# A change to a kernel

A Trainium2 kernel in raw Bass. Each change is traced through the code before it is run; then its result is given, and at the end why.

## The inputs

From the reference program:

~~~python
D_MODEL = 1024
BATCH = 1
SEQ = 256
DEPTH = 2
CHUNK = 64
N_MIXERS = 2
LRU_WIDTH = D_MODEL
LRU_BLOCKS = 8
LRU_BLOCK = LRU_WIDTH // LRU_BLOCKS
CONV_WIDTH = 4
LRU_C = 8.0
FOX_HEADS = 16
FOX_HEAD_DIM = D_MODEL // FOX_HEADS
Q_BLOCK = 2 * CHUNK
D_FF = 7 * D_MODEL // 2
N_EXPERTS = 8
TOP_K = 2
RMS_EPS = 1e-6
N_LRU = (DEPTH + 1) // 2
N_FOX = DEPTH // 2
N_DENSE = (DEPTH + 1) // 2
N_MOE = DEPTH // 2
kernel_name = "hybrid_rglru_fox_moe_trunk"
_drawn_inputs = setup_inputs
def setup_inputs(seed: int = 0) -> dict:
    key = jax.random.key(seed)
    ks = jax.random.split(key, 24)
    f32 = jnp.float32
    nrm = lambda k, shape, s: jax.random.normal(k, shape, f32) * s
    D = D_MODEL
    u = jax.random.uniform(ks[8], (N_LRU, LRU_WIDTH), f32, minval=0.9, maxval=0.999)
    a0 = u ** (1.0 / LRU_C)
    log_lambda = jnp.log(a0) - jnp.log1p(-a0)
    return {
        "x": nrm(ks[0], (BATCH, SEQ, D), 1.0),
        "norm_mix": 1.0 + nrm(ks[1], (DEPTH, D), 0.01),
        "norm_ffn": 1.0 + nrm(ks[2], (DEPTH, D), 0.01),
        "lru_w_in": nrm(ks[3], (N_LRU, D, 2 * LRU_WIDTH), D ** -0.5),
        "lru_conv_w": nrm(ks[4], (N_LRU, CONV_WIDTH, LRU_WIDTH), CONV_WIDTH ** -0.5),
        "lru_conv_b": nrm(ks[5], (N_LRU, LRU_WIDTH), 0.01),
        "lru_w_a": nrm(ks[6], (N_LRU, LRU_BLOCKS, LRU_BLOCK, LRU_BLOCK), LRU_BLOCK ** -0.5),
        "lru_b_a": nrm(ks[7], (N_LRU, LRU_WIDTH), 0.01),
        "lru_w_x": nrm(ks[9], (N_LRU, LRU_BLOCKS, LRU_BLOCK, LRU_BLOCK), LRU_BLOCK ** -0.5),
        "lru_b_x": nrm(ks[10], (N_LRU, LRU_WIDTH), 0.01),
        "lru_log_lambda": log_lambda,
        "lru_w_out": nrm(ks[11], (N_LRU, LRU_WIDTH, D), LRU_WIDTH ** -0.5),
        "fox_w_in": nrm(ks[12], (N_FOX, D, 4 * D + FOX_HEADS), D ** -0.5),
        "fox_b_f": jax.random.uniform(ks[13], (N_FOX, FOX_HEADS), f32, minval=1.0, maxval=6.0),
        "fox_q_gain": 1.0 + nrm(ks[14], (N_FOX, FOX_HEAD_DIM), 0.01),
        "fox_k_gain": 1.0 + nrm(ks[15], (N_FOX, FOX_HEAD_DIM), 0.01),
        "fox_w_out": nrm(ks[16], (N_FOX, D, D), D ** -0.5),
        "ffn_w_gate": nrm(ks[17], (N_DENSE, D, D_FF), D ** -0.5),
        "ffn_w_up": nrm(ks[18], (N_DENSE, D, D_FF), D ** -0.5),
        "ffn_w_down": nrm(ks[19], (N_DENSE, D_FF, D), D_FF ** -0.5),
        "moe_router": nrm(ks[20], (N_MOE, D, N_EXPERTS), D ** -0.5),
        "moe_w_gate": nrm(ks[21], (N_MOE, N_EXPERTS, D, D_FF), D ** -0.5),
        "moe_w_up": nrm(ks[22], (N_MOE, N_EXPERTS, D, D_FF), D ** -0.5),
        "moe_w_down": nrm(ks[23], (N_MOE, N_EXPERTS, D_FF, D), D_FF ** -0.5),
    }
def setup_inputs(seed=0):
    import zlib
    import numpy as np
    out = dict(_drawn_inputs(seed))
    spreads = {}
    factors = {'lru_b_a': 8.0, 'lru_b_x': 4.031, 'fox_q_gain': 4.012, 'fox_k_gain': 4.042}
    for name, (base, spread) in spreads.items():
        noise = np.random.default_rng([zlib.crc32(name.encode()), seed]).standard_normal(out[name].shape)
        drawn = base * np.exp(spread * noise) if base else spread * noise
        out[name] = __import__('jax').numpy.asarray(drawn.astype(out[name].dtype))
    for name, factor in factors.items():
        out[name] = (out[name] * factor).astype(out[name].dtype)
    return out
~~~

## The kernel

This version passes the check below. Parts that the changes do not touch are left out, as marked.

~~~python
from contextlib import ExitStack
import concourse.bass as bass
from concourse import mybir
P = 128
D = 1024
KT = D // P
T = 256
TT = T // P
F = 3584
CW = 512
UK = 4
FC = F // CW
H = 16
HD = D // H
# ... lines 15 to 22 left out
RR = 6
FFN_UNITS = FC * 6
# ... lines 25 to 44 left out
def group_table(jobs):
    units, place = [], {}
# ... lines 47 to 66 left out
def at(count, per, i):
    return count if i is None else i * per + count
class Group:
    def __init__(self, kinds, first, groups, i=None):
        self.kinds, self.jobs, self.i, self.m0, self.g0 = kinds, len(kinds), i, first, groups
        self.table, self.place = TABLES[kinds]
    def units(self, n):
        return at(self.m0 + n, 2 * FFN_UNITS, self.i)
# ... lines 75 to 82 left out
    def landed(self, pos):
# ... lines 84 to 90 left out
    return EARLY.index(m) if group in (None, FIRST_H) and m in EARLY else None
# ... lines 92 to 96 left out
def hybrid_trunk(nc, x, norm_mix, norm_ffn, lru_w_in, lru_conv_w, lru_conv_b, lru_w_a, lru_b_a, lru_w_x, lru_b_x,
                 lru_log_lambda, lru_w_out, fox_w_in, fox_b_f, fox_q_gain, fox_k_gain, fox_w_out, ffn_w_gate,
                 ffn_w_up, ffn_w_down, moe_router, moe_w_gate, moe_w_up, moe_w_down, out):
    with ExitStack() as ctx:
        def sem(name):
            return ctx.enter_context(nc.semaphore(name))
        def sb(name, shape, dt=F32, where=None):
            return (where or ctx).enter_context(nc.sbuf_tensor(name, shape, dt))
        ps = ctx.enter_context(nc.psum_tensor("ps", [P, 8, CW], F32))
        raw = sb("raw", [P, RR, UK * CW])
        whi = sb("whi", [P, HR, UK * CW], F32R)
        wlo = sb("wlo", [P, LR, UK * CW], F32R)
        X = sb("X", [P, TT, D])
        with ExitStack() as r3:
            rows3 = sb("rows3", [P, 3 * D], where=r3)
        with ExitStack() as l3:
            yl_hi, yl_lo = (sb(s, [P, D], F32R, where=l3) for s in ("yl_hi", "yl_lo"))
            xl = sb("xl", [P, KT, P], F32R, where=l3)
        sb("rows3_home", [P, 3 * D])
        xn = rows3[:, 0:TT * D].rearrange("p (t d) -> p t d", t=TT)
        junk = rows3[:, TT * D:]
        hT_hi = sb("hT_hi", [P, KT, T], F32R)
        hT_lo = sb("hT_lo", [P, KT, T], F32R)
        ident = sb("ident", [P, P])
# ... lines 121 to 123 left out
        mask = sb("mask", [P, T])
        mask_r = sb("mask_r", [P, T], F32R)
# ... lines 126 to 128 left out
        par = sb("par", [P, 96])
# ... lines 130 to 134 left out
        rstd = sb("rstd", [P, 8])
        mhalf = sb("mhalf", [P, H])
        PAR_CONVW, PAR_CONVB, PAR_BA, PAR_BX, PAR_LAM, PAR_MIX, PAR_FFN = 0, 32, 40, 48, 56, 64, 80
        GAIN = [PAR_MIX, PAR_FFN, PAR_MIX + KT, PAR_FFN + KT]
        wf = sb("wf", [P, KT, H])
        wf2 = sb("wf2", [P, KT, 2 * H], F32R)
# ... lines 141 to 143 left out
        nFT = sb("nFT", [P, T], F32R)
# ... lines 145 to 148 left out
        rw = sb("rw", [P, KT, E])
        rw2 = sb("rw2", [P, KT, 2 * E], F32R)
# ... lines 151 to 154 left out
        with ExitStack() as a1:
            xpad = sb("xpad", [P, KT, CONV - 1 + T], where=a1)
            xc = sb("xc", [P, KT, T], where=a1)
            rg = sb("rg", [P, KT, T], where=a1)
            gi = sb("gi", [P, KT, T], where=a1)
            av = sb("av", [P, KT, T], where=a1)
# ... lines 161 to 166 stand in the diff
            fT_lo = sb("fT_lo", [P, 2, 4, T], F32R, where=a2)
        with ExitStack() as a3:
            oT_hi = sb("oT_hi", [P, KT, T], F32R, where=a3)
            oT_lo = sb("oT_lo", [P, KT, T], F32R, where=a3)
            qT = sb("qT", [P, KT, T], where=a3)
            kT = sb("kT", [P, KT, T], where=a3)
# ... lines 173 to 175 left out
        with ExitStack() as a4:
# ... lines 177 to 190 left out
            S = sb("S", [P, TT, 2 * P], F32R, where=a4)
            ST = sb("ST", [P, 2, T], F32R, where=a4)
# ... lines 193 to 206 left out
        qf = xpad[:, :, 0:T]
# ... lines 208 to 216 left out
        LEFT, RIGHT = range(UK), range(UK, KT)
        T_BANK = {"H": (2, 2), "HL": (0, 4)}
        landed = [sem(f"landed{i}") for i in range(RR)]
        hi_done = sem("hi_done")
        lo_done = sem("lo_done")
        used = sem("used")
        x_in, par_in, wax_in, small_in, gb_in = (sem(s) for s in ("x_in", "par_in", "wax_in", "small_in", "gb_in"))
        consts, pow_done, gx_done = sem("consts"), sem("pow_done"), sem("gx_done")
        par_T, xn_T, gate_r, gate_i, f_mm, f_cum, f_T, qk_T, scored, probs_T, pv_done, o_T, routed, slotted = (
            sem(s) for s in ("par_T", "xn_T", "gate_r", "gate_i", "f_mm", "f_cum", "f_T", "qk_T", "scored",
                             "probs_T", "pv_done", "o_T", "routed", "slotted"))
        sumsq, h_hi, lam_exp, small_hi, xp_in, gelu, sig_r, sig_i, a_exp, th_done, mult_done, z_hi = (
            sem(s) for s in ("sumsq", "h_hi", "lam_exp", "small_hi", "xp_in", "gelu", "sig_r", "sig_i", "a_exp",
                             "th_done", "mult_done", "z_hi"))
        f_silu, f_ahi, squared, f_exp, fT_hi_done, qk_done, v_done, g_sig, exped, pT_done, o_hi, w_exp, hn_hi_done = (
            sem(s) for s in ("f_silu", "f_ahi", "squared", "f_exp", "fT_hi_done", "qk_done", "v_done", "g_sig",
                             "exped", "pT_done", "o_hi", "w_exp", "hn_hi_done"))
        chain, par_done, ms_done, xn_done, h_lo, conv_done, lam_neg, lam_done, small_lo, m2_done, z_done, z_lo = (
            sem(s) for s in ("chain", "par_done", "ms_done", "xn_done", "h_lo", "conv_done", "lam_neg", "lam_done",
                             "small_lo", "m2_done", "z_done", "z_lo"))
        x_done, f_act, f_alo, f_neg, f_log, f_negF, fT_lo_done, ssq_done, qn_done, nmax = (
            sem(s) for s in ("x_done", "f_act", "f_alo", "f_neg", "f_log", "f_negF", "fT_lo_done", "ssq_done",
                             "qn_done", "nmax"))
        o_done, o_lo, hn_done, hn_lo_done, picked, w_diff, blocks, zeros, edges, qkg_done, const_r = (
            sem(s) for s in ("o_done", "o_lo", "hn_done", "hn_lo_done", "picked", "w_diff", "blocks",
                             "zeros", "edges", "qkg_done", "const_r"))
        m_T, m_TS, m_gat = (sem(s) for s in ("m_T", "m_TS", "m_gat"))
        m_scat = [sem(f"m_scat{j}") for j in range(2)]
        m_yhi, m_silu, m_thi, m_ST, m_xh = (sem(s) for s in ("m_yhi", "m_silu", "m_thi", "m_ST", "m_xh"))
        m_ylo, m_acc, m_act, m_tlo, m_S, m_xl, m_col, m_fin = (
            sem(s) for s in ("m_ylo", "m_acc", "m_act", "m_tlo", "m_S", "m_xl", "m_col", "m_fin"))
        l_gcopy, l_gsum, l_silu, l_ucopy, l_usum, l_act, l_T, l_thi, l_tlo = (
# ... lines 249 to 254 stand in the diff
        def swiglu_units(gate, up, dn):
            def d(c):
                return [(dn, c * UK, j) for j in range(2)]
            for c in range(FC):
# ... lines 259 to 286 left out
        block = ctx.enter_context(nc.Block())
        @block.sync
        def _(sp):
            for t in range(TT):
                sp.dma_start(X[:, t], x[0, t * P:(t + 1) * P, :]).then_inc(x_in, 16)
# ... lines 292 to 299 stand in the diff
                    sp.dma_start(wax[:, 0], lru_w_a[0].rearrange("h i j -> i h j")).then_inc(wax_in, 16)
                    sp.dma_start(wax[:, 1], lru_w_x[0].rearrange("h i j -> i h j")).then_inc(wax_in, 16)
            def expert_load(group, i, experts):
                job, matrix, row, col, width = group.table[i]
                tiles = UK * CW // width
                src = expert_w[matrix][bass.ds(experts[job], 1), row * P:(row + tiles) * P, col:col + width].rearrange(
                    "o (k p) n -> p (o k) n", p=P)
                m = group.m0 + i
                n = early_at(m, group)
                if n is not None:
# ... lines 310 to 316 stand in the diff
                expert_load(FIRST_H, i, (0,))
            sp.wait_ge(probs_T, 12)
            expert_load(FIRST_H, EARLY[0] - N_MOE, (0,))
            for i in (5, 6):
                expert_load(FIRST_H, i, (0,))
            sp.wait_ge(o_T, 4)
            expert_load(FIRST_H, EARLY[1] - N_MOE, (0,))
            for i in range(7, FFN_UNITS):
                if N_MOE + i not in EARLY:
                    expert_load(FIRST_H, i, (0,))
            def expert_at(col):
                return sp.value_load(ids[0:1, col], min_val=0, max_val=E - 1)
            sp.wait_ge(blocks, 1)
            second = expert_at(slice(2, 3))
            for i in range(FFN_UNITS):
                expert_load(SECOND_H, i, (second,))
            loops = sp.value_load(nblk_i[0:1, 0:1], min_val=LOOPS, max_val=LOOPS_MAX)
            def pair_loads(n):
                experts = tuple(expert_at(bass.ds(n * 2 + 4 + job, 1)) for job in range(2))
                for i in range(2 * FFN_UNITS):
                    expert_load(Group("HL", PAIRS_M, 2, n), i, experts)
            pair_loads(0)
            with sp.Fori(1, loops) as n:
                pair_loads(n)
            pair_loads(loops)
            for n in range(4):
                j, t = n // 2, n % 2
                sp.wait_ge(m_fin, n + 1)
                sp.dma_start(out[0, t * P:(t + 1) * P, j * CW:(j + 1) * CW], X[:, t, j * CW:(j + 1) * CW]
                             ).then_inc(out_done, 16)
            sp.wait_ge(out_done, 64)
        @block.gpsimd
        def _(pool):
            pool.memset(ident[:], 0.0).then_inc(consts, 1)
# ... lines 351 to 357 left out
            pool.affine_select(out=ident[:], in_=ident[:], compare_op=ALU.not_equal, fill=1.0, base=0,
# ... lines 359 to 361 left out
            pool.affine_select(out=mask[:, P:T], in_=mask[:, P:T], compare_op=ALU.is_ge, fill=NEG, base=0,
                               pattern=[[-1, P]], channel_multiplier=1).then_inc(consts, 1)
            pool.memset(nFT[:].bitcast(F32), 0.0).then_inc(consts, 1)
            def rms_pow(r):
                pool.wait_ge(ms_done, r + 1)
                pool.tensor_tensor(rstd[:, 2 * r:2 * r + 2], ms[:, 2 * r:2 * r + 2], mhalf[:, 0:2],
                                   ALU.pow).then_inc(pow_done, 1)
# ... lines 369 to 373 left out
            for half in range(2):
                for i, g in enumerate((fox_q_gain, fox_k_gain)):
# ... lines 376 to 383 left out
            for cc in range(4):
                pool.wait_ge(ssq_done, 2 * cc + 2)
                pool.tensor_tensor(ssq[:, 2], ssq[:, 1], mhalf[:], ALU.pow).then_inc(pow_done, 1)
                pool.wait_ge(pow_done, 3 + 2 * cc + 1)
                pool.tensor_tensor(ssq[:, 2].rearrange("p (t h) -> p t h", t=TT),
                                   ssq[:, 2].rearrange("p (t h) -> p t h", t=TT),
                                   rstd[:, 4:6].unsqueeze(2).to_broadcast([P, TT, 8]), ALU.mult).then_inc(pow_done, 1)
            pool.wait_ge(o_T, 4)
            pool.dma_start(gb[:], norm_ffn[1].partition_broadcast(P)).then_inc(gb_in, 16)
            pool.wait_ge(x_done, 6)
            pool.memset(tab[:], 0.0).then_inc(zeros, 1)
            pool.memset(ST[:, 1].bitcast(F32), 0.0).then_inc(zeros, 1)
            pool.memset(weight[:], 0.0).then_inc(zeros, 1)
# ... lines 397 to 403 stand in the diff
                while first + nxt[0] <= min(first + n, last):
                    m = first + nxt[0]
                    n_early = early_at(m, group)
                    if n_early is not None:
                        src = early[n_early]
                        act.wait_ge(early_in[n_early], 16)
                    else:
                        pos = raw_place(m, group)[0]
                        src = raw[:, pos % RR]
                        act.wait_ge(landed[pos % RR], (group or FIRST_H).landed(pos))
                    if m >= HR:
                        act.wait_ge(used, (group or FIRST_H).units(m - HR + 1 - (group or FIRST_H).m0))
                    nc.scalar.activation(whi[:, m % HR], src, ACT.Copy).then_inc(hi_done, 1)
                    nxt[0] += 1
            def squares(r):
                nc.scalar.activation(junk[:], X[:, 0, :], ACT.Square, accum_out=ss[:, 2 * r:2 * r + 1]
                                     ).then_inc(sumsq, 1)
            def stream_squares(r, half):
                for t in range(TT):
                    act.wait_ge(x_done, 2 * r - 1 + half)
                    act.wait_ge(sumsq, 4 * r - 3 + 2 * half + t)
                    nc.scalar.activation(junk[:, 0:CW], X[:, t, half * CW:(half + 1) * CW], ACT.Square,
                                         accum_out=ssh[:, r % 2, half, t:t + 1]).then_inc(sumsq, 1)
            def transposed_hi(r, ks=range(KT)):
                for k in ks:
                    act.wait_ge(xn_T, 4 * r + k // 2 + 1)
                    nc.scalar.activation(hT_hi[:, k], ps[:, T_BANK0[r] + k // 2, (k % 2) * T:(k % 2 + 1) * T], ACT.Copy,
                                         scale=par[:, GAIN[r] + k:GAIN[r] + k + 1]).then_inc(h_hi, 1)
            for load in par_loads[0:4]:
# ... lines 433 to 441 stand in the diff
            for ch in range(2):
                hi_to(2 * ch + 3)
                act.wait_ge(used, 2 * ch + 2)
                for i in range(2):
                    bank = 4 + 2 * ch + i
                    nc.scalar.activation(xpad[:, 4 * ch + 2 * i:4 * ch + 2 * i + 2, CONV - 1:],
                                         ps[:, bank].rearrange("p (c t) -> p c t", t=T), ACT.Copy).then_inc(xp_in, 1)
            for ch in range(2):
                hi_to(6 + ch)
                for ready, done, dst, par0, bank0 in ((gate_r, sig_r, rg, PAR_BA, 4), (gate_i, sig_i, gi, PAR_BX, 6)):
                    for i in range(4):
                        c = 4 * ch + i
                        act.wait_ge(ready, 2 * (c // 2) + 2)
                        nc.scalar.activation(dst[:, c], ps[:, bank0 + i // 2, (i % 2) * T:(i % 2 + 1) * T],
                                             ACT.Sigmoid, bias=par[:, par0 + c:par0 + c + 1]).then_inc(done, 1)
            act.wait_ge(lam_done, 2)
            act.wait_ge(sig_r, KT)
            for c in range(KT):
                nc.scalar.activation(av[:, c], rg[:, c], ACT.Exp, scale=lt[:, 4, c:c + 1]).then_inc(a_exp, 1)
                nc.scalar.activation(rg[:, c], rg[:, c], ACT.Tanh, scale=lt[:, 5, c:c + 1]).then_inc(th_done, 1)
# ... lines 462 to 466 left out
            for ch in range(2):
                act.wait_ge(used, 2 * ch + 6)
# ... lines 469 to 471 left out
            for g in range(2):
                act.wait_ge(z_done, g + 1)
                nc.scalar.activation(hT_hi[:, 4 * g:4 * g + 4], yb[:, 4 * g:4 * g + 4], ACT.Copy).then_inc(z_hi, 1)
# ... lines 475 to 478 left out
            nc.scalar.activation(wf2[:, :, 0:H], wf[:], ACT.Copy).then_inc(small_hi, 1)
            nc.scalar.activation(rw2[:, :, 0:E], rw[:], ACT.Copy).then_inc(small_hi, 1)
# ... lines 481 to 483 left out
            transposed_hi(1, LEFT)
            hi_to(N_FFN + 2)
            stream_squares(1, 1)
            transposed_hi(1, RIGHT)
            act.wait_ge(pow_done, 2)
            for c in range(FC):
                hi_to(N_FFN + base(c) + (4 if c else 5))
                act.wait_ge(used, N_FFN + base(c) + (2 if c else 3))
                if c:
                    act.wait_ge(ff_T, c)
                for t in range(TT):
                    nc.scalar.activation(sil[:, t], ps[:, t], ACT.Silu, scale=rstd[:, 2 + t:3 + t]).then_inc(f_silu, 1)
                hi_to(N_FFN + base(c) + 7)
                act.wait_ge(ff_T, c + 1)
                nc.scalar.activation(fT_hi[:, c % 2].rearrange("p c t -> p (c t)"),
                                     ps[:, 2:4].rearrange("p b n -> p (b n)"), ACT.Copy).then_inc(f_ahi, 1)
# ... lines 500 to 505 left out
            for cc in range(5):
# ... lines 507 to 509 left out
                act.wait_ge(used, m + 1)
# ... lines 511 to 520 left out
                if 1 <= cc <= 4:
                    q = cc - 1
                    dst = (qT if q < 2 else kT)[:, 4 * (q % 2):4 * (q % 2) + 4]
                    act.wait_ge(qk_T, q + 1)
                    act.wait_ge(qkg_done, 1)
                    nc.scalar.activation(dst.rearrange("p c t -> p (c t)"),
                                         ps[:, 2 * q:2 * q + 2].rearrange("p b n -> p (b n)"), ACT.Copy,
                                         scale=qkg[:, q // 2:q // 2 + 1]).then_inc(qk_done, 1)
                if cc == 4:
                    for t in range(TT):
                        nc.scalar.activation(V[:, t, 0:CW], ps[:, bank + t], ACT.Copy,
                                             scale=rstd[:, 4 + t:5 + t]).then_inc(v_done, 1)
                if cc == 2:
                    act.wait_ge(f_T, 1)
                    nc.scalar.activation(nFT[0:H, :], ps[0:H, 0, 0:T], ACT.Copy).then_inc(fT_hi_done, 1)
# ... lines 536 to 549 left out
            def probs_hi(*rounds):
                for r in rounds:
# ... lines 552 to 554 left out
                    nc.scalar.activation(pT[:, r % 2].rearrange("p a k -> p (a k)"),
                                         ps[:, 3 * (1 - r // 3 % 2) + r % 3], ACT.Copy).then_inc(pT_done, 1)
            def late_values_hi():
                act.wait_ge(used, N_FOX + 14)
# ... lines 559 to 561 left out
            def gate_sigmoid(half):
                act.wait_ge(used, N_FOX + 12 + 4 * half)
# ... lines 564 to 566 left out
            def outputs_T_hi(*rounds):
                for r in rounds:
                    act.wait_ge(o_T, r + 1)
                    nc.scalar.activation(oT_hi[:, 2 * r:2 * r + 2].rearrange("p k t -> p (k t)"), ps[:, O_BANKS[r]],
                                         ACT.Copy).then_inc(o_hi, 1)
# ... lines 572 to 608 left out
            for t in range(TT):
                act.wait_ge(hn_done, t + 1)
                nc.scalar.activation(hn_hi[:, t], hn[:, t], ACT.Copy).then_inc(hn_hi_done, 1)
# ... lines 612 to 617 left out
            def gathered_hi(group):
                act.wait_ge(m_gat, group.nth(1, 2))
                if group.jobs == 1:
                    nc.scalar.activation(xg_hi[:].rearrange("p k s -> p (k s)"), both(4), ACT.Copy).then_inc(m_xh, 1)
                else:
                    nc.scalar.activation(xg_hi[:], pair_view()[:, :, 0:P], ACT.Copy)
                    nc.scalar.activation(xl[:, :, 0:HD], pair_view()[:, :, P:P + HD], ACT.Copy).then_inc(m_xh, 1)
            def gathered_lo(group):
                act.wait_ge(m_gat, group.nth(2, 2))
                if group.jobs == 1:
                    nc.scalar.activation(xg_lo[:].rearrange("p k s -> p (k s)"), both(6), ACT.Copy).then_inc(m_xl, 1)
                else:
                    nc.scalar.activation(xg_lo[:], pair_view()[:, :, 0:P], ACT.Copy)
                    nc.scalar.activation(xl[:, :, HD:P], pair_view()[:, :, P:P + HD], ACT.Copy).then_inc(m_xl, 1)
            def y_to_hi(job, done, weighed):
                act.wait_ge(used, done)
# ... lines 634 to 636 left out
            def silu(group, p):
                act.wait_ge(used, group.units(group.unit("G", 0, p, -1) + 1))
                nc.scalar.activation(gt[:, 0:PAIR_W[p]], both(4, PAIR_W[p]), ACT.Silu).then_inc(m_silu, 1)
            def act_T_hi(group, p):
                bank = T_BANK[group.kinds][p > 0]
                act.wait_ge(m_T, group.nth(p + 1, PAIRS))
                nc.scalar.activation(aT_hi[:, p % 2].rearrange("p a s -> p (a s)")[:, 0:PAIR_W[p]],
                                     both(bank, PAIR_W[p]), ACT.Copy).then_inc(m_thi, 1)
            def light_copy(group, kind, p):
                act.wait_ge(used, group.units(group.unit(kind, 1, p, -1) + 1))
# ... lines 647 to 692 left out
            def pair(group, following):
                unit = group.unit
                nxt[0] = 2
                y_to_hi(1, group.units(-1), group.nth(0))
                hi_to(2, group)
                y_to_hi(0, group.units(0), group.nth(0))
# ... lines 699 to 725 left out
                if following is None:
                    hi_to(2 * FFN_UNITS - 1, group)
# ... lines 728 to 735 left out
            pair(Group("HL", PAIRS_M, 2, 0), Group("HL", PAIRS_M + 2 * FFN_UNITS, 3, 0))
            with act.Fori(1, loops) as n:
                pair(Group("HL", PAIRS_M, 2, n), Group("HL", PAIRS_M + 2 * FFN_UNITS, 3, n))
            last = Group("HL", PAIRS_M, 2, loops)
            pair(last, None)
            y_to_hi(1, last.units(2 * FFN_UNITS - 1), last.nth(1))
            for h in range(2):
                act.wait_ge(*((left_done, 1), (used, last.units(2 * FFN_UNITS)))[h])
                nc.scalar.activation(y_hi[0][:, h * CW:(h + 1) * CW], ps[:, h], ACT.Copy, scale=weight[:, 0:1]
                                     ).then_inc(m_yhi, 1)
        @block.tensor
# ... lines 747 to 753 stand in the diff
                        mm(dst(t), hi, whi[:, m % HR, k * CW:(k + 1) * CW], start=first and k == 0, stop=False)
                        mm(dst(t), hi, wlo[:, m % LR, k * CW:(k + 1) * CW], start=False, stop=False)
                        ins = mm(dst(t), lo, whi[:, m % HR, k * CW:(k + 1) * CW], start=False, stop=last and k == UK - 1)
                        if between is not None:
# ... lines 758 to 765 stand in the diff
                        kk = half * UK + k
                        wh, wl = (w[:, m % n, k * CW + c * P:k * CW + (c + 1) * P] for w, n in ((whi, HR), (wlo, LR)))
                        mm(dst, wh, hT_hi[:, kk], start=half == 0 and k == 0 and c % 2 == 0, stop=False,
                           skip_group_check=True)
                        mm(dst, wh, hT_lo[:, kk], start=False, stop=False, skip_group_check=True)
                        ins = mm(dst, wl, hT_hi[:, kk], start=False, stop=half == 1 and k == UK - 1,
                                 skip_group_check=True)
                ins.then_inc(used, 1)
            def transposes(src, done, banks=(0, 1, 2, 3), k0=0):
                for n, bank in enumerate(banks):
                    for k in range(2):
                        for t in range(TT):
                            ins = nc.tensor.transpose(ps[:, bank, k * T + t * P:k * T + (t + 1) * P],
                                                      src(t, k0 + 2 * n + k), ident[:])
                    ins.then_inc(done, 1)
            def of_xn(t, k):
                return xn[:, t, k * P:(k + 1) * P]
            def stream_transposes(r, half):
                pe.wait_ge(x_done, 2 * r - 1 + half)
                bank = T_BANK0[r] + 2 * half
                transposes(lambda t, k: X[:, t, k * P:(k + 1) * P], xn_T, (bank, bank + 1), UK * half)
            def of_hT(k, t):
                return hT_hi[:, k, t * P:(t + 1) * P], hT_lo[:, k, t * P:(t + 1) * P]
            pe.wait_ge(consts, 9)
# ... lines 790 to 797 stand in the diff
                        c = 4 * ch + i
                        if g == 0:
                            pe.wait_ge(conv_done, c + 1)
                        if i == 0 and ch:
# ... lines 802 to 812 stand in the diff
                    pe.wait_ge(xp_in, 4)
                    for ch in range(2):
                        lru_gates(ch)
            for i in range(4):
                if i < 2:
# ... lines 818 to 824 left out
            def ffn_transposes(c):
                pe.wait_ge(f_act, 2 * c + 2)
                for k in range(UK):
                    for t in range(TT):
                        ins = nc.tensor.transpose(ps[:, 2 + k // 2, (k % 2) * T + t * P:(k % 2) * T + (t + 1) * P],
                                                  sil[:, t, k * P:(k + 1) * P], ident[:])
# ... lines 831 to 836 left out
            pe.wait_ge(h_lo, 12)
# ... lines 838 to 840 left out
            pe.wait_ge(h_lo, 16)
# ... lines 842 to 880 left out
            for cc in range(5):
# ... lines 882 to 889 left out
                for half in range(2):
                    if cc == 0:
                        pe.wait_ge(h_lo, 16 + 4 * half + 4)
# ... lines 893 to 897 left out
                if cc == 2:
# ... lines 899 to 901 left out
                    mm(ps[:, 7, 64 + H:64 + 2 * H], upper[:], fx[:, 7, 1], start=False, stop=True,
                       skip_group_check=True).then_inc(f_cum, 1)
                if 1 <= cc <= 4:
                    qk_transposes(cc - 1)
            def scores(i, *parts):
                s, p = i // 2, i % 2
                rows = slice(p * HD, (p + 1) * HD)
                for qt in range(TT):
                    for part in range(1 + qt):
# ... lines 911 to 919 left out
                        mm(ps[:, bank].rearrange("p (j k) -> p j k", k=w)[:, :, w - P:w], ident_r[:],
                           mask_r[:, P:T].unsqueeze(1).to_broadcast([P, CW // w, P]), start=False, stop=False,
                           skip_group_check=True)
                        for n, j in enumerate(js):
                            c = 4 * s + j
                            dst = ps[:, bank, n * w:(n + 1) * w]
                            qs = slice(qt * P, (qt + 1) * P)
                            ins = mm(dst, qT[rows, c, qs], kT[rows, c, 0:w], start=False, stop=True,
                                     skip_group_check=True)
# ... lines 929 to 938 left out
            def values(*rounds):
                for r in rounds:
# ... lines 941 to 943 left out
                    for a in range(4):
# ... lines 945 to 948 left out
                        dst = ps[:, 3 * (1 - i % 2), (4 * qt + j) * HD:(4 * qt + j + 1) * HD]
                        ins = mm(dst, pT[:, r % 2, a], V[:, kt, vs], start=r % 3 == 0 and a == 0, stop=kt == qt,
                                 skip_group_check=True)
# ... lines 952 to 1037 left out
            def router(ks):
                for k in ks:
                    pe.wait_ge(h_lo, 24 + k + 1)
                    for t in range(TT):
                        hi, lo = of_hT(k, t)
                        for n, a in enumerate((hi, lo)):
                            ins = mm(ps[:, 7, t * 2 * E:(t + 1) * 2 * E], a, rw2[:, k],
                                     start=t == 0 and k == 0 and n == 0, stop=k == KT - 1 and n == 1,
                                     skip_group_check=True)
# ... lines 1047 to 1052 left out
            router(RIGHT).then_inc(routed, 1)
# ... lines 1054 to 1064 left out
            mm(ps[:, 7, 64:64 + E], ones[:], sel[:, 1], start=False, stop=True,
               skip_group_check=True).then_inc(slotted, 1)
            keep_busy(4)
            def gather(group, part):
# ... lines 1069 to 1071 left out
                for k in range(KT):
                    bank = 4 + k // per + (2 * part if group.jobs == 1 else 0)
                    for t in range(TT):
                        ins = mm(ps[:, bank, k % per * wide:(k % per + 1) * wide], h[:, t, k * P:(k + 1) * P],
                                 S[:, t, 0:wide], start=k % per == 0 and t == 0, stop=t == 1, skip_group_check=True)
                ins.then_inc(m_gat, 1)
            def scatter(jobs, j):
                for t in range(TT):
                    for job in jobs:
                        for q, y in enumerate((y_hi[job], y_lo[job])):
                            ins = mm(ps[:, 2 * j + t], ST[:, job, t * P:(t + 1) * P], y[:, j * CW:(j + 1) * CW],
                                     start=job == jobs[0] and q == 0, stop=job == jobs[-1] and q == 1)
                ins.then_inc(m_scat[j], 1)
            def selection_transposes(group):
                for job in range(group.jobs):
                    for t in range(TT):
                        mm(ps[:, 0, job * T + t * P:job * T + (t + 1) * P], S[:, t, job * P:(job + 1) * P],
                           ident_r[:], start=job == 0 and t == 0, stop=True, skip_group_check=True)
                for job in range(group.jobs):
                    for t in range(TT):
                        ins = mm(ps[:, 1, 2 * job:2 * job + 2], S[:, t, job * P:(job + 1) * P].bitcast(F32),
                                 cols[:, TT + t], start=job == 0 and t == 0, stop=t == 1, skip_group_check=True)
                ins.then_inc(m_TS, 1)
            def act_transposes(group, p):
                bank = T_BANK[group.kinds][p > 0]
                pe.wait_ge(m_act, group.nth(p + 1, PAIRS))
                for a in range(PAIR_W[p] // P):
                    ins = nc.tensor.transpose(ps[:, bank + a // 4, a % 4 * P:(a % 4 + 1) * P],
                                              gt[:, a * P:(a + 1) * P], ident[:])
                ins.then_inc(m_T, 1)
            def light_transposes(group, p):
                pe.wait_ge(l_act, group.light(p + 1, PAIRS))
                for a in range(PAIR_W[p] // P):
                    ins = nc.tensor.transpose(ps[:, (6 if p else 2) + a // 4, a % 4 * P:(a % 4 + 1) * P],
                                              gl[:, a * P:(a + 1) * P], ident[:])
                ins.then_inc(l_T, 1)
            def light_sum(group, kind, p):
                copied, summed = (l_gcopy, l_gsum) if kind == "G" else (l_ucopy, l_usum)
                pe.wait_ge(copied, group.light(p + 1, PAIRS))
                for h in range(PAIR_W[p] // CW):
                    ins = mm(ps[:, 6 + h], shift[HD:P], gl_lo[:, h * CW:(h + 1) * CW], start=False, stop=True,
                             skip_group_check=True)
                ins.then_inc(summed, 1)
# ... lines 1115 to 1121 stand in the diff
                        cols = slice(k * D + h * CW, k * D + (h + 1) * CW)
                        mm(ps[:, h], hi, whi[:, hs, cols], start=False, stop=False)
                        mm(ps[:, h], hi, wlo[:, ls, cols], start=False, stop=False)
                        ins = mm(ps[:, h], lo, whi[:, hs, cols], start=False, stop=k == UK // 2 - 1)
                    ins.then_inc((left_done, used)[h], 1)
# ... lines 1127 to 1133 stand in the diff
                    hi, lo = src(k)
                    for h in range(width // CW):
                        cols = slice(k * width + h * CW, k * width + (h + 1) * CW)
                        mm(ps[:, bank + h], hi, whi[:, hs, cols], start=first and k == 0, stop=False)
                        mm(ps[:, bank + h], hi, wlo[:, ls, cols], start=False, stop=False)
                        ins = mm(ps[:, bank + h], lo, whi[:, hs, cols], start=False, stop=last and k == tiles - 1)
                ins.then_inc(used, 1)
# ... lines 1141 to 1147 stand in the diff
                    for h in range(width // CW):
                        cols = slice(k * width + h * CW, k * width + (h + 1) * CW)
                        mm(ps[:, bank + h], src(k), whi[:, hs, cols], start=first and k == 0, stop=False)
                        ins = mm(ps[:, bank + h], src(k), wlo[:, ls, cols], start=False, stop=last and k == tiles - 1)
                ins.then_inc(used, 1)
# ... lines 1153 to 1169 left out
            def single(group, following):
                pe.wait_ge(m_xh, group.nth(1))
                pe.wait_ge(m_xl, group.nth(1))
                for p in range(PAIRS):
# ... lines 1174 to 1179 left out
                    if p == 0 and group is SECOND_H:
# ... lines 1181 to 1186 left out
                    for n in range(PAIR_U[p]):
                        half_unit(group, "U", 0, p, n)
                        if p == 0 and n == 1:
                            if group is SECOND_H:
# ... lines 1191 to 1209 left out
            def pair(group, following):
# ... lines 1211 to 1260 left out
                if following is not None:
# ... lines 1262 to 1264 left out
                if following is not None:
# ... lines 1266 to 1268 left out
                if following is not None:
# ... lines 1270 to 1280 left out
            pair(Group("HL", PAIRS_M, 2, 0), Group("HL", PAIRS_M + 2 * FFN_UNITS, 3, 0))
            with pe.Fori(1, loops) as n:
                pair(Group("HL", PAIRS_M, 2, n), Group("HL", PAIRS_M + 2 * FFN_UNITS, 3, n))
# ... lines 1284 to 1286 left out
            for job in (1, 0):
                for j in range(2):
                    pe.wait_ge(m_ylo, last.twice(5 + j if job == 0 else 4))
                    for t in range(TT):
                        for q, y in enumerate((y_hi[job], y_lo[job])):
                            ins = mm(ps[:, 4 + 2 * j + t], ST[:, job, t * P:(t + 1) * P], y[:, j * CW:(j + 1) * CW],
                                     start=job == 1 and q == 0, stop=job == 0 and q == 1)
                        if job == 0:
                            ins.then_inc(m_scat[j], 1)
        @block.vector
        def _(dve):
            links = [0]
            def link(ins):
# ... lines 1300 to 1312 stand in the diff
                        dve.wait_ge(used, m - LR + 1 if group is None else group.units(nxt[0] - LR + 1))
                    nc.vector.tensor_tensor(wlo[:, m % LR], src, whi[:, m % HR].bitcast(F32),
                                            ALU.subtract).then_inc(lo_done, 1)
                    nxt[0] += 1
            def mean_squares(r):
                nc.vector.tensor_tensor_reduce(xn[:, 1], X[:, 1], X[:, 1], 1.0, 0.0, ALU.mult, ALU.add,
# ... lines 1319 to 1323 left out
            def stream_mean_squares(r, half):
                dve.wait_ge(sumsq, 4 * r - 1 + 2 * half)
                m = ms[:, 2 * r:2 * r + 2]
                if half == 0:
                    link(nc.vector.tensor_scalar(m, ssh[:, r % 2, 0], 1.0 / D, EPS, ALU.mult, ALU.add))
# ... lines 1329 to 1342 stand in the diff
                                                   in1=hT_hi[:, k].bitcast(F32), op0=ALU.mult, op1=ALU.subtract
                                                   ).then_inc(h_lo, 1)
            def log1p(y, tmp):
                den, s, s2 = tmp
                link(nc.vector.tensor_scalar(den, y, 2.0, None, ALU.add))
# ... lines 1348 to 1354 left out
                link(nc.vector.scalar_tensor_tensor(out=den, in0=den, scalar=1.0, in1=s, op0=ALU.add, op1=ALU.mult))
                return den
            def add_to_x(bank, j):
                xj = X[:, :, j * CW:(j + 1) * CW]
                nc.vector.tensor_tensor(xj, ps[:, bank:bank + 2], xj, ALU.add).then_inc(x_done, 1)
# ... lines 1360 to 1371 stand in the diff
                                           ).then_inc(lam_neg, 1)
            dve.wait_ge(lam_exp, 1)
            half_log = log1p(lt[:, 1], (lt[:, 2], lt[:, 3], lt[:, 4]))
            link(nc.vector.tensor_scalar(lt[:, 3], lam, -1.0, 0.0, ALU.mult, ALU.max))
# ... lines 1376 to 1380 left out
            for ch in range(2):
                lo_to(2 * ch + 3)
                cs = range(4 * ch, 4 * ch + 4)
                for w in range(CONV):
                    for c in cs:
                        src = xpad[:, c, w:w + T]
                        scale = par[:, PAR_CONVW + 8 * w + c:PAR_CONVW + 8 * w + c + 1]
                        if w == 0:
                            dve.wait_ge(xp_in, c // 2 + 1)
                            ins = nc.vector.tensor_scalar(xc[:, c], src, scale, par[:, PAR_CONVB + c:PAR_CONVB + c + 1],
                                                          ALU.mult, ALU.add)
                        else:
                            ins = nc.vector.scalar_tensor_tensor(out=xc[:, c], in0=src, scalar=scale, in1=xc[:, c],
# ... lines 1394 to 1396 left out
                        elif c == cs[-1]:
# ... lines 1398 to 1428 left out
            nc.vector.tensor_copy(ident_r[:], ident[:]).then_inc(const_r, 1)
            nc.vector.tensor_tensor(head_row[:], ident[:, 0:H], ident[:, 32:32 + H], ALU.add).then_inc(const_r, 1)
            nc.vector.tensor_copy(mask_r[:], mask[:]).then_inc(const_r, 1)
            nc.vector.tensor_copy(shift[HD:P, 0:HD], ident[HD:P, HD:P]).then_inc(const_r, 1)
            nc.vector.tensor_copy(shift[HD:P, HD:P], ident[HD:P, 0:HD]).then_inc(const_r, 1)
# ... lines 1434 to 1437 left out
            for j in range(2):
                lo_to(N_IN + 2 * j + 3)
                dve.wait_ge(used, N_IN + 2 * j + 2)
# ... lines 1441 to 1453 left out
            dve.wait_ge(pow_done, 2)
            for c in range(FC):
                lo_to(N_FFN + base(c) + 5)
                dve.wait_ge(used, N_FFN + base(c) + 4)
# ... lines 1458 to 1468 left out
            dve.wait_ge(used, N_FOX - 1)
# ... lines 1470 to 1472 left out
            dve.wait_ge(used, N_FOX)
# ... lines 1474 to 1477 left out
            dve.wait_ge(pow_done, 3)
            link(nc.vector.tensor_tensor(rms2, rstd[:, 4:6], rstd[:, 4:6], ALU.mult))
            link(nc.vector.tensor_scalar(rms2, rms2, 1.0 / HD, None, ALU.mult))
            for cc in range(5):
# ... lines 1482 to 1513 left out
                if cc < 4:
                    dve.wait_ge(pow_done, 3 + 2 * cc + 2)
# ... lines 1516 to 1578 left out
            for j in range(2):
                lo_to(N_MOE + j)
                dve.wait_ge(used, N_FOXOUT + j + 3)
# ... lines 1582 to 1595 left out
            dve.wait_ge(pow_done, 12)
# ... lines 1597 to 1684 left out
            def y_to_lo(job, count):
                dve.wait_ge(m_yhi, count)
# ... lines 1687 to 1693 left out
            def product(group, p):
                n, bank = PAIR_W[p], 6 if group.jobs == 1 else 4
                dve.wait_ge(used, group.units(group.unit("U", 0, p, -1) + 1))
# ... lines 1697 to 1820 left out
~~~

## The check

Each version is built for the chip and then run in the instruction-level simulator with its race detector on. The run must end, and the outputs must be finite and agree with the reference within bounds. A version can fail by a data race, a semaphore race, a deadlock, NaN or inf, wrong values, a read of memory that it has not written, or a refusal by the build. The simulator fills memory that was never written with NaN and refuses most reads of bytes that still belong to an earlier tile.

## Change 1, to the kernel above

~~~diff
--- before.py
+++ after.py
@@ -161,6 +161,7 @@
             yb = sb("yb", [P, KT, T], where=a1)
             wax = yb[:].rearrange("p k t -> p (k t)").rearrange("p (g c j) -> p g c j", g=2, c=KT)
             lt = sb("lt", [P, 6, 8], where=a1)
+            h_f = sb("h_f", [P, UK, T], where=a1)
         with ExitStack() as a2:
             sil = sb("sil", [P, TT, CW], where=a2)
             fT_hi = sb("fT_hi", [P, 2, 4, T], F32R, where=a2)
@@ -249,6 +250,7 @@
             sem(s) for s in ("l_gcopy", "l_gsum", "l_silu", "l_ucopy", "l_usum", "l_act", "l_T", "l_thi", "l_tlo"))
         out_done, sumsq_v, par_in2, ff_T = sem("out_done"), sem("sumsq_v"), sem("par_in2"), sem("ff_T")
         left_done = sem("left_done")
+        h_f_done, xn_act = sem("h_f_done"), sem("xn_act")
         early_in = [sem(f"early_in{i}") for i in range(len(EARLY))]
         def unit_of(w, rows, col):
             return w[rows * P:(rows + UK) * P, col * CW:(col + 1) * CW].rearrange("(k p) n -> p k n", p=P)
@@ -292,8 +294,10 @@
             for load in par_loads[4:]:
                 sp.dma_start(*load).then_inc(par_in2, 16)
             for n, (w, rows, col) in enumerate(front_units()):
-                if n >= RR:
-                    sp.wait_ge(lo_done, n - RR + 1)
+                if n == RR:
+                    sp.wait_ge(used, 1)
+                elif n > RR:
+                    sp.wait_ge(lo_done, n - RR)
                 sp.dma_start(raw[:, n % RR].rearrange("p (k n) -> p k n", k=UK), unit_of(w, rows, col)
                              ).then_inc(landed[n % RR], 16)
                 if n == 4:
@@ -310,7 +314,7 @@
                     sp.dma_start(early[n].rearrange("p (k n) -> p k n", k=tiles), src).then_inc(early_in[n], 16)
                 else:
                     pos, before = raw_place(m, group)
-                    sp.wait_ge(lo_done, group.units(before + 1 - group.m0))
+                    sp.wait_ge(lo_done, group.units(before - group.m0))
                     sp.dma_start(raw[:, pos % RR].rearrange("p (k n) -> p k n", k=tiles), src
                                  ).then_inc(landed[pos % RR], 16)
             for i in range(5):
@@ -397,7 +401,7 @@
             rms_pow(3)
         @block.scalar
         def _(act):
-            nxt = [0]
+            nxt = [1]
             def hi_to(n, group=None):
                 first = 0 if group is None else group.m0
                 last = N_MOE + LR - 1 if group is None else first + group.jobs * FFN_UNITS - 1
@@ -433,9 +437,16 @@
                 act.dma_start(*load).then_inc(par_in, 16)
             act.wait_ge(x_in, 32)
             squares(0)
-            hi_to(0)
+            act.wait_ge(pow_done, 1)
+            nc.scalar.activation(xn[:, 1], X[:, 1], ACT.Copy, scale=rstd[:, 1:2]).then_inc(xn_act, 1)
             act.wait_ge(par_done, 1)
-            transposed_hi(0)
+            for k in LEFT:
+                act.wait_ge(xn_T, k // 2 + 1)
+                nc.scalar.activation(h_f[:, k], ps[:, k // 2, (k % 2) * T:(k % 2 + 1) * T], ACT.Copy,
+                                     scale=par[:, GAIN[0] + k:GAIN[0] + k + 1]).then_inc(h_f_done, 1)
+            transposed_hi(0, RIGHT)
+            hi_to(1)
+            transposed_hi(0, LEFT)
             hi_to(2)
             act.wait_ge(lam_neg, 1)
             nc.scalar.activation(lt[:, 1], lt[:, 0], ACT.Exp).then_inc(lam_exp, 1)
@@ -747,7 +758,7 @@
         def _(pe):
             mm = nc.tensor.matmul
             def tokens_unit(m, b, src, k0, tiles, dst, first, last, steps=range(UK), between=None):
-                pe.wait_ge(lo_done, at(m + 1, FFN_UNITS, b))
+                pe.wait_ge(lo_done, at(m, FFN_UNITS, b))
                 for k in steps:
                     for t in range(tiles):
                         hi, lo = src(k0 + k, t)
@@ -758,8 +769,18 @@
                             between(k * tiles + t)
                     if k == UK - 1:
                         ins.then_inc(used, 1)
+            def landed_unit(bank):
+                pe.wait_ge(landed[0], 16)
+                for c in range(4):
+                    dst = ps[:, bank + c // 2, (c % 2) * T:(c % 2 + 1) * T]
+                    for k in range(UK):
+                        if c == 0:
+                            pe.wait_ge(h_f_done, k + 1)
+                        ins = mm(dst, raw[:, 0, k * CW + c * P:k * CW + (c + 1) * P], h_f[:, k],
+                                 start=k == 0 and c % 2 == 0, stop=False, skip_group_check=True)
+                ins.then_inc(used, 1)
             def weights_unit(m, bank, half):
-                pe.wait_ge(lo_done, m + 1)
+                pe.wait_ge(lo_done, m)
                 for c in range(4):
                     dst = ps[:, bank + c // 2, (c % 2) * T:(c % 2 + 1) * T]
                     for k in range(UK):
@@ -790,8 +811,13 @@
             pe.wait_ge(par_in, 16 * 4)
             pe.wait_ge(par_in2, 16 * 3)
             nc.tensor.transpose(ps[:, 7, 0:96], par_rows[:], ident[0:96, 0:96]).then_inc(par_T, 1)
-            pe.wait_ge(xn_done, 2)
-            transposes(of_xn, xn_T)
+            for t, done in enumerate((xn_done, xn_act)):
+                pe.wait_ge(done, 1)
+                for k in range(KT):
+                    ins = nc.tensor.transpose(ps[:, k // 2, k % 2 * T + t * P:k % 2 * T + (t + 1) * P], of_xn(t, k),
+                                              ident[:])
+                    if t == 1 and k % 2 == 1:
+                        ins.then_inc(xn_T, 1)
             def lru_gates(ch):
                 for g, (bank0, done, read) in enumerate(((4, gate_r, sig_r), (6, gate_i, sig_i))):
                     for i in range(4):
@@ -802,11 +828,11 @@
                             pe.wait_ge(read, 4)
                         mm(ps[:, bank0 + i // 2, (i % 2) * T:(i % 2 + 1) * T], wax[:, g, c], xc[:, c],
                            start=i % 2 == 0, stop=True, skip_group_check=True).then_inc(done, 1)
-            for n in range(8):
-                if n < 2:
-                    pe.wait_ge(h_lo, 4 * n + 4)
-                if n == 0:
-                    pe.wait_ge(par_done, 1)
+            pe.wait_ge(par_done, 1)
+            landed_unit(4)
+            for n in range(1, 8):
+                if n < 3:
+                    pe.wait_ge(h_lo, 4 * n)
                 weights_unit(n, (4, 6, 0, 2)[n // 2], n % 2)
                 if n == 4:
                     pe.wait_ge(wax_in, 32)
@@ -1115,7 +1141,7 @@
             def last_unit(group, p, n):
                 i = group.unit("D", 0, p, n)
                 hs, ls = (group.m0 + i) % HR, (group.m0 + i) % LR
-                pe.wait_ge(lo_done, group.units(i + 1))
+                pe.wait_ge(lo_done, group.units(i))
                 for h in range(2):
                     for k in range(UK // 2):
                         hi, lo = aT_hi[:, p % 2, 2 * n + k], aT_lo[:, p % 2, 2 * n + k]
@@ -1127,7 +1153,7 @@
             def heavy_unit(group, i, src, bank, first, last, middle):
                 tiles, width = UK * CW // group.table[i][4], group.table[i][4]
                 hs, ls = (group.m0 + i) % HR, (group.m0 + i) % LR
-                pe.wait_ge(lo_done, group.units(i + 1))
+                pe.wait_ge(lo_done, group.units(i))
                 for k in range(tiles):
                     if middle is not None and k == tiles // 2:
                         light_sum(group, *middle)
@@ -1141,7 +1167,7 @@
             def light_unit(group, i, src, bank, first, last, middle):
                 tiles, width = UK * CW // group.table[i][4], group.table[i][4]
                 hs, ls = (group.m0 + i) % HR, (group.m0 + i) % LR
-                pe.wait_ge(lo_done, group.units(i + 1))
+                pe.wait_ge(lo_done, group.units(i))
                 for k in range(tiles):
                     if middle is not None and k == tiles // 2:
                         light_sum(group, *middle)
@@ -1300,13 +1326,13 @@
                 links[0] += 1
                 ins.then_inc(chain, 1)
                 dve.wait_ge(chain, links[0])
-            nxt = [0]
+            nxt = [1]
             def lo_to(n, group=None):
                 first = 0 if group is None else group.m0
                 last = N_MOE + LR - 1 if group is None else first + group.jobs * FFN_UNITS - 1
                 while first + nxt[0] <= min(first + n, last):
                     m = first + nxt[0]
-                    dve.wait_ge(hi_done, m + 1 if group is None else group.units(nxt[0] + 1))
+                    dve.wait_ge(hi_done, m if group is None else group.units(nxt[0]))
                     n_early = early_at(m, group)
                     src = raw[:, raw_place(m, group)[0] % RR] if n_early is None else early[n_early]
                     if m >= LR:
@@ -1329,14 +1355,9 @@
                 else:
                     nc.vector.scalar_tensor_tensor(out=m, in0=ssh[:, r % 2, 1], scalar=1.0 / D, in1=m, op0=ALU.mult,
                                                    op1=ALU.add).then_inc(ms_done, 1)
-            def normalise(r, count):
-                dve.wait_ge(pow_done, count)
-                for t in range(TT):
-                    nc.vector.tensor_scalar(xn[:, t], X[:, t], rstd[:, 2 * r + t:2 * r + t + 1], None, ALU.mult
-                                            ).then_inc(xn_done, 1)
             def transposed_lo(r, ks=range(KT)):
                 for k in ks:
-                    dve.wait_ge(h_hi, 8 * r + 2 * (k // 2) + 2)
+                    dve.wait_ge(h_hi, 8 * r + 2 * (k // 2) + 2 if r else (k + UK) % KT + 1)
                     nc.vector.scalar_tensor_tensor(out=hT_lo[:, k],
                                                    in0=ps[:, T_BANK0[r] + k // 2, (k % 2) * T:(k % 2 + 1) * T],
                                                    scalar=par[:, GAIN[r] + k:GAIN[r] + k + 1],
@@ -1360,12 +1381,14 @@
             dve.wait_ge(x_in, 32)
             mean_squares(0)
             nc.vector.memset(xpad[:, :, 0:CONV - 1], 0.0).then_inc(edges, 1)
-            normalise(0, 1)
+            dve.wait_ge(pow_done, 1)
+            nc.vector.tensor_scalar(xn[:, 0], X[:, 0], rstd[:, 0:1], None, ALU.mult).then_inc(xn_done, 1)
             dve.wait_ge(par_T, 1)
             nc.vector.tensor_copy(par[:], ps[:, 7, 0:96]).then_inc(par_done, 1)
-            lo_to(0)
             dve.wait_ge(par_done, 1)
-            transposed_lo(0)
+            transposed_lo(0, RIGHT)
+            lo_to(1)
+            transposed_lo(0, LEFT)
             lo_to(2)
             lam = par[:, PAR_LAM:PAR_LAM + KT]
             nc.vector.scalar_tensor_tensor(out=lt[:, 0], in0=lam, scalar=-1.0, in1=lam, op0=ALU.mult, op1=ALU.min
~~~

### Trace

1. Hunks in order.
- Allocations: `h_f` [P, 4, 256] F32 (4096 bytes per partition) at the end of scope `a1`; semaphores `h_f_done`, `xn_act`.
- SP: front loads wait `used` 1 at n = 6 and `lo_done` n - 6 above that; expert loads wait one less on `lo_done`.
- ACT: `nxt = [1]`; ACT writes `xn[:, 1]`, then `h_f` from banks 0-1, then `hT_hi` RIGHT, `hi_to(1)`, LEFT.
- PE: `lo_done` thresholds drop by one in the five unit functions; new `landed_unit`; token-major transposes; loop from n = 1 with `h_lo` 4n.
- DVE: `nxt = [1]`, `hi_done` one lower; `normalise` gone; `transposed_lo` has a new `h_hi` threshold for r = 0; RIGHT before LEFT.

2. `h_f` space. The printed `a1` tensors take xpad 8288, four at 8192, yb 8192 and lt 192, which is 49440 bytes; with `h_f` it is 53536. The scopes a1 to a4 overlap and a4 is partly left out, so the total cannot be formed; growth is 4 KiB. `h_f` is last read by the first PE unit, long before the work of the later scopes.

3. Ring counts. Does removing unit 0 from the hi/lo stream shift something wrongly? Units 1..m now give `hi_done` = m and `lo_done` = m. DVE waits `hi_done` m, or `group.units(nxt[0])`, which is also m. PE waits `lo_done` m. In a loop trip n the `at` term adds n × 2 × FFN_UNITS on both sides, so the offset holds. SP at n = 7 waits `lo_done` 1, meaning unit 1 is finished, which is the unit in slot 1. An expert load waits `before`, the index of the old unit in the slot. Consistent.

4. Slot 0 of `raw`. Its reader is now PE: `pe.wait_ge(landed[0], 16)`. The load n = 6 waits `used` 1, which the last matmul of `landed_unit` raises, and matmuls complete in order. Can a second increment meet the wait for 16? No: the second DMA on `landed[0]` starts only after that `used` increment. ACT needs slot 0 next for unit 6 and takes its own landed threshold.

5. whi/wlo slots. Unit 0 writes no slot. A unit m at or above HR waits `used` m - HR + 1, and `used` still counts unit 0. The slot waits stay right.

6. `xn`. DVE writes `xn[:, 1]` as the scratch output of `mean_squares(0)`. ACT's new write of the same half follows `pow_done` 1, which follows `ms_done` 1. The lines between the scratch write and `ms_done` are left out, but `ms` depends on that reduction's sum. `rstd[:, 1:2]` is written by the same pow. X is covered by `x_in` 32. PE waits `xn_done` 1 for t = 0 and `xn_act` 1 for t = 1.

7. Transposes. Each goes to bank k // 2, column (k % 2)·256 + t·128, so every region is written once. `xn_T` rises at t = 1 with k = 1, 3, 5, 7, to 4. At `xn_T` = j, bank j - 1 is complete, and PE then writes only later banks. ACT's reads of bank k // 2 wait k // 2 + 1. No PE/ACT bank overlap.

8. `landed_unit`. Operands are raw and `h_f`, both F32 in SBUF, K = 128, 128 stationary columns, 256 moving; output in banks 4 and 5. `start` is true for k = 0 and c = 0, 2, which clears each bank once; c = 1, 3 find their bits clear and overwrite. Later `weights_unit(1, 4, 1)` adds with start false. The product of unrounded values equals hi/lo to better precision. `h_f_done` k + 1 is waited for on c = 0, and later c reuse it.

9. PE order. n = 1 waits `h_lo` 4: the first four are RIGHT, which half 1 reads. n = 2 waits `h_lo` 8: all of LEFT too. n = 4 writes bank 0, after all eight `h_lo`, hence after all eight `h_hi` and ACT's `h_f` reads. Bank 7 is written from n = 2, after `par_done`. Each engine's first wait chain (par_T, par_done, xn_T, h_f_done, h_hi, hi_done 1) runs forward; no cycle appears.

10. The new threshold in `transposed_lo`: `dve.wait_ge(h_hi, 8 * r + 2 * (k // 2) + 2 if r else (k + UK) % KT + 1)`. For r = 0:
- k = 4 waits 1, k = 5 waits 2, k = 6 waits 3, k = 7 waits 4.
- k = 0 waits 5, k = 1 waits 6, k = 2 waits 7, k = 3 waits 8.
ACT produces `hT_hi` in the order 4, 5, 6, 7, 0, 1, 2, 3, so the data dependency is exact: the DVE instruction for k reads `hT_hi[:, k]` after it is written.

11. Does the bank still have one reader at a time? `in0` for k = 4 is `ps[:, T_BANK0[r] + k // 2, 0:256]`. T_BANK0[0] is not printed, but ACT and DVE use the same base. At `h_hi` = 1 ACT goes on to k = 5, `ps` in the same bank at columns 256:512, with its `xn_T` 3 already met. DVE is released at that same moment for k = 4. Both read one bank in all 128 partitions. What holds them apart? ACT does not wait on DVE between k = 4 and k = 5, and DVE waits only for 1. Nothing does.

12. Other pairs: k = 6 with ACT's k = 7 (wait 3, ACT runs the fourth); k = 0 with ACT's k = 1 (wait 5); k = 2 with ACT's k = 3 (wait 7). Four pairs in all. The old threshold for k = 4 was 6, both halves of the bank finished on ACT; for k = 0 it was 2. The pairwise rounding kept ACT out of the bank, and r > 0 keeps it.

13. Is a read against a read a fault? The Trainium skill's page on PSUM says every pairing of two different engines among these in one bank and quadrant raises the collision error, ScalarE read with VectorE read included, at disjoint columns too, and that the readers mostly get wrong data. The columns differ here, but the bank and quadrants are the same. The suspicion stays open and becomes the finding.

14. Could timing hide it? DVE may be late for k = 4, since it waits only for its own `par_done`, which ACT also had to pass long before. It is therefore idle at `h_hi` 1 and starts as ACT starts k = 5. The overlap is the usual schedule.

15. Weighing. Counts, slots, `xn`, `landed_unit` and the order of halves all close. The single fault is the unordered ACT and DVE access to one PSUM bank during the first transposed normalisation, met before the first heavy unit. The values would be right in a simulator that ignores banks; one whose detector tracks them stops here. Forecast: a PSUM bank conflict, the remaining doubt being whether two reads are reported.

Verdict before the run: it fails with a data race (chance of passing: 30 in 100).

### Result

The version failed with a data race.

~~~text
PsumBankConflict: PSUM bank conflict (core 0): DVE READ(ps) and the earlier Activation READ(ps) both use PSUM bank 2, partitions 0-31, and nothing orders them: the earlier instruction is Activation instruction #12 and engine DVE is only synchronized with Activation instructions through #11.
Prior Instruction I-2142 : ACT Activation wait:S[xn_T]>=3 out=[dt.float32r@hT_hi_set+1280:[[2048, 128], [1, 256]]] in=[dt.float32@ps_set+1280:[[4096, 128], [1, 256]], 0, dt.float32@par_set+69:[[96, 128], [1, 1]], 0] func=ActivationFunctionType.Copy  update:S[h_hi]++1
Current Instruction I-12036 : DVE TensorScalarPtr wait:S[h_hi]>=1 out=[dt.float32r@hT_lo_set+1024:[[2048, 128], [1, 256]]] in=[dt.float32@ps_set+1024:[[4096, 128], [1, 256]], dt.float32@par_set+68:[[96, 128], [1, 1]], dt.float32@hT_hi_set+1024:[[2048, 128], [1, 256]]] op0=AluOpType.mult reverse0=False op1=AluOpType.subtract reverse1=False apply_transpose=False is_tensor_scalar_addr=False is_scalar_tensor_tensor=True is_tensor_tensor_scan=False negate_second_output=False  update:S[h_lo]++1
~~~

## Trying a fix

Steps 11 to 13 found it: DVE's k = 4 read (`ps_set+1024`, `S[h_hi]>=1`) meets ACT's k = 5 read (`ps_set+1280`) in bank 2. DVE must wait for both halves; rounding the new threshold to pairs cures all four pairs from step 12.

~~~diff
--- before.py
+++ after.py
@@ -1358,5 +1358,5 @@
             def transposed_lo(r, ks=range(KT)):
                 for k in ks:
-                    dve.wait_ge(h_hi, 8 * r + 2 * (k // 2) + 2 if r else (k + UK) % KT + 1)
+                    dve.wait_ge(h_hi, 8 * r + 2 * (k // 2) + 2 if r else (k + UK) % KT // 2 * 2 + 2)
                     nc.vector.scalar_tensor_tensor(out=hT_lo[:, k],
                                                    in0=ps[:, T_BANK0[r] + k // 2, (k % 2) * T:(k % 2 + 1) * T],
~~~

For r = 0 the waits become 2, 2, 4, 4 on RIGHT and 6, 6, 8, 8 on LEFT, so ACT has left each bank before DVE enters. The `h_f` reads come earlier on ACT. ACT reaches every count without needing `h_lo`, so no cycle appears. What remains is `h_f`, whose overlap with left-out tensors of the other scopes cannot be counted, and any later fault that the stopped run hid. Chance of passing: 80 in 100.

The patched version passed the check.

The run confirms that the pairwise threshold orders DVE behind both ACT reads of each bank; the patched version was not run on a chip. The patch cures the fault and keeps the new order of halves, `landed_unit` and the smaller ring counts. It gives up the start of DVE's even k beside ACT's odd k, which was the conflict itself. The `h_f` space and the counts passed with it.

## Why change 1 failed

The rule that decides the case is that two engines may not be in one PSUM bank and the same quadrant of 32 partitions with nothing ordering them; readiness of the element read is not enough. The message states it, and the Trainium skill's PSUM page agrees. Before the change, `8 * r + 2 * (k // 2) + 2` made DVE wait until ACT had read both halves. On a chip. the skill page reports the collision error and mostly wrong data in colliding reads, so an overlap would do harm; this kernel was not run there.

The trace in hindsight. Steps 11 to 13 decided it. Recounted: the eight thresholds of step 10, the four pairs of step 12, the old thresholds 6 and 2, and the 49440 and 53536 bytes all hold. The result settles step 15's doubt: two reads are reported. The patched version passes with the counts, `landed_unit` and the slot changes in place. The overlap in time in step 14 is likely, but the message shows missing order and not timing. Steps 2 and 6 rested partly on left-out lines: the overlapping scopes, and what lies between the scratch write of `xn[:, 1]` and `ms_done`. Steps 3 and 4 also relied on `raw_place` and the body of `landed`, which are left out. No second fault showed.

To carry over. When a wait threshold is rewritten for a new processing order, check that it still orders the access against the other engine's accesses to the same PSUM bank and quadrant, whatever their columns, and not only that the element read is ready; two unordered reads of disjoint columns there are a conflict too.
